# A change to a kernel

A Trainium2 kernel in Tile for eight cores. Each change is traced through the code before it is run; then its result is given, and at the end why.

## The inputs

From the reference program:

~~~python
D_MODEL = 1024
BATCH = 1
SEQ = 512
DEPTH = 2
CHUNK = 64
N_MIXERS = 2
RWKV_HEAD = 64
RWKV_HEADS = D_MODEL // RWKV_HEAD
DECAY_LORA = 64
AAA_LORA = 64
MV_LORA = 32
GATE_LORA = 160
GN_EPS = 64e-5
CONV_WIDTH = 31
FFN_CONV_WIDTH = 3
D_FF = 2816
MEM_TOKENS = 256
XATTN_HEADS = 4
XATTN_HEAD_DIM = D_MODEL // XATTN_HEADS
NORM_EPS = 1e-6
LN_EPS = 1e-5
kernel_name = 'hybrid_rwkv7_conformer_memxattn_trunk'
~~~

The reference program's inputs, by name, type and shape, before any split over the cores:

~~~text
x: bfloat16 [1, 512, 1024]
mem: bfloat16 [1, 256, 1024]
mem_norm_g: bfloat16 [1024]
norm_mix_g: bfloat16 [2, 1024]
norm_xattn_g: bfloat16 [2, 1024]
norm_ffn_g: bfloat16 [2, 1024]
final_norm_g: bfloat16 [1024]
rwkv_mu: bfloat16 [1, 6, 1024]
rwkv_w_r: bfloat16 [1, 1024, 1024]
rwkv_w_k: bfloat16 [1, 1024, 1024]
rwkv_w_v: bfloat16 [1, 1024, 1024]
rwkv_w_o: bfloat16 [1, 1024, 1024]
rwkv_w0: bfloat16 [1, 1024]
rwkv_w1: bfloat16 [1, 1024, 64]
rwkv_w2: bfloat16 [1, 64, 1024]
rwkv_a0: bfloat16 [1, 1024]
rwkv_a1: bfloat16 [1, 1024, 64]
rwkv_a2: bfloat16 [1, 64, 1024]
rwkv_g1: bfloat16 [1, 1024, 160]
rwkv_g2: bfloat16 [1, 160, 1024]
rwkv_k_k: bfloat16 [1, 1024]
rwkv_k_a: bfloat16 [1, 1024]
rwkv_r_k: bfloat16 [1, 16, 64]
rwkv_ln_g: bfloat16 [1, 1024]
rwkv_ln_b: bfloat16 [1, 1024]
rwkv_v0: bfloat16 [0, 1024]
rwkv_v1: bfloat16 [0, 1024, 32]
rwkv_v2: bfloat16 [0, 32, 1024]
conv_w_in: bfloat16 [1, 1024, 2048]
conv_b_in: bfloat16 [1, 2048]
conv_dw: bfloat16 [1, 31, 1024]
conv_dw_b: bfloat16 [1, 1024]
conv_ln_g: bfloat16 [1, 1024]
conv_ln_b: bfloat16 [1, 1024]
conv_w_out: bfloat16 [1, 1024, 1024]
conv_b_out: bfloat16 [1, 1024]
xattn_w_q: bfloat16 [2, 1024, 1024]
xattn_w_kv: bfloat16 [2, 1024, 2048]
xattn_w_o: bfloat16 [2, 1024, 1024]
ffn_w_in: bfloat16 [2, 1024, 5632]
ffn_dw: bfloat16 [2, 3, 5632]
ffn_w_out: bfloat16 [2, 2816, 1024]
~~~

## The kernel

This version passes the check below. Parts that the changes do not touch are left out, as marked.

~~~python
from contextlib import ExitStack
import numpy as np
import ml_dtypes
import concourse.bass as bass
from concourse import mybir
F32 = mybir.dt.float32
BF = mybir.dt.bfloat16
HF = mybir.dt.float16
FR = mybir.dt.float32r
A = mybir.AluOpType
AF = mybir.ActivationFunctionType
AX = mybir.AxisListType
C8 = ("core_a", "core_b", "hbm")
C4 = ("core_a", "core_b")
G8 = [list(range(8))]
EC = float(np.exp(-0.5))
def _dbg(*a):
    pass
def input_shard_spec():
    return {
        "mem": (None, "hbm", None),
        "rwkv_w_r": (None, None, C8),
# ... lines 23 to 59 left out
def kernel(tc, ins, outs):
    nc = tc.nc
    out = outs[0]
    V, S, P, T = nc.vector, nc.scalar, nc.gpsimd, nc.tensor
# ... lines 64 to 66 left out
    ET = mybir.EngineType
    ms_ctx = tc.manual_schedule(engines={ET.Activation, ET.SP, ET.PE, ET.DVE, ET.Pool})
    ctab = nc.inline_tensor(_const_table(), name="ctab")
    NCT = 128 * 5 + 512 + 768 + 128 + 64
    with (
        tc.tile_pool(name="cst", bufs=1) as cp,
        tc.tile_pool(name="big", bufs=3) as bigp,
        tc.tile_pool(name="wrk", bufs=1) as wp,
# ... lines 75 to 78 left out
    ):
        S.preload_act_table_set("natural_log_exp_and_others")
        def dep(inst, prev):
            tc.add_manual_dep(inst.ins, prev.ins.name,
                              mybir.DependencyInfo(mybir.DependencyClass.Sync, mybir.DependencyReason.DATA), reason="gate")
        kp_ = st_l.enter_context(tc.tile_pool(name="wkv", bufs=1))
        ap_ = st_r.enter_context(tc.tile_pool(name="pha", bufs=1, side="right"))
        def ps(nm):
            return pp.tile([128, 512], F32, tag="b", name=nm)
        def psb(nm, dt=HF):
            return pp.tile([128, 1024], dt, tag="b", name=nm)
        def ag(dst, src, pat, kw="repeat"):
            with tc.collective(replica_groups=G8, shared_outs=[dst], sems=1) as cc:
                (recv,) = cc.sems
                inc = cc.remote_dma_broadcast_einops(dst, src, remote_sem=recv, **{kw: pat})
                cc.wait_inc(recv, inc, acquire=[dst])
        def bc(ap, n):
            return ap.unsqueeze(len(ap.shape)).broadcast_to(list(ap.shape) + [n])
        sd = nc.sync.dma_start
        xt = ap_.tile([128, 4, 1024], BF, name="xt")
        xsrc = ins["x"][0].rearrange("(b p) d -> b p d", p=128)
        sd(out=xt[:, 0], in_=xsrc[0])
        CT = cp.tile([128, NCT], BF, name="CT")
# ... lines 102 to 105 left out
        BO = CT[:, 128:256]
        CENT = CT[:, 256:384]
        BOM = CT[:, 384:512]
        ONESD = CT[:, 512:640]
        MA = CT[:, 640:1152]
        LV = [CT[:, 1152 + 128 * l:1152 + 128 * (l + 1)] for l in range(6)]
        LV0T = CT[:, 1920:2048]
        I64 = CT[:, 2048:2112]
        gv = cp.tile([128, 2, 13, 4], BF, name="gv")
# ... lines 115 to 118 left out
        wk0 = ap_.tile([128, 2, 4, 128], BF, name="wk0")
        wr0 = ap_.tile([128, 2, 4, 128], BF, name="wr0")
        wv0 = ap_.tile([128, 2, 4, 128], BF, name="wv0")
        w1w = ap_.tile([128, 2, 4, 64], BF, name="w1w")
        w1a = ap_.tile([128, 2, 4, 64], BF, name="w1a")
        w1g = ap_.tile([128, 2, 4, 160], BF, name="w1g")
        def ldw(t, n):
            sd(out=t[:].rearrange("p a j c -> p a (j c)"), in_=ins[n][0].rearrange("(a p j) c -> p a (j c)", a=2, p=128))
        rows = ap_.tile([48, 128], BF, name="rows")
        V.memset(rows[:], 0.0)
        wag2 = ap_.tile([128, 3, 128], BF, name="wag2")
# ... lines 130 to 138 left out
        sd(out=rows[3:4, :], in_=ins["rwkv_k_a"][:, :])
        ldw(wv0, "rwkv_w_v")
        sd(out=rows[4:5, :], in_=ins["rwkv_ln_g"][:, :])
        sd(out=rows[5:6, :], in_=ins["rwkv_ln_b"][:, :])
# ... lines 143 to 147 left out
        def load_xw(l, pool):
            wq = pool.tile([128, 8, 256], BF, tag="wq", name="wq")
            wk = pool.tile([128, 8, 256], BF, tag="wk", name="wk")
            wv = pool.tile([128, 8, 256], BF, tag="wv", name="wv")
            wo = pool.tile([128, 2, 1024], BF, name="wo")
            h256 = (pid // 2) * 256
            def ld_q():
                for a in range(2):
                    yield sd(out=wq[:, a * 4:a * 4 + 4], in_=ins["xattn_w_q"][l, a * 512:a * 512 + 512].rearrange("(p j) e -> p j e", p=128))
            def ld_kv(t, o_):
                for a in range(2):
                    yield sd(out=t[:, a * 4:a * 4 + 4],
                             in_=ins["xattn_w_kv"][l][a * 512:a * 512 + 512, bass.ds(h256 + o_, 256)].rearrange("(p j) e -> p j e", p=128))
            def ld_o():
                yield sd(out=wo[:], in_=ins["xattn_w_o"][l].rearrange("(c p) d -> p c d", p=128))
            return (wq, wk, wv, wo), (ld_q, lambda: ld_kv(wk, 0), lambda: ld_kv(wv, 1024), ld_o)
        def run_ld(fns, gate=None):
            for fn in fns:
                for d_ in fn():
                    if gate is not None:
                        dep(d_, gate)
        def load_win(l, gate=None):
            win = rp.tile([128, 8, 2, 352], BF, tag="win", name="win")
            for a in range(2):
                for g in range(2):
                    d_ = sd(out=win[:, a * 4:a * 4 + 4, g, :],
                            in_=ins["ffn_w_in"][l][a * 512:a * 512 + 512, bass.ds(pid * 352 + g * 2816, 352)].rearrange("(p j) c -> p j c", p=128))
                    if gate is not None:
                        dep(d_, gate)
            return win
        def load_wout(l, mbs, gate=None, qs=(0, 1, 2, 3), t=None):
            ts = []
            src = ins["ffn_w_out"][l].rearrange("(r q) d -> q r d", r=8)
            for mb in mbs:
                n = min(128, 352 - mb * 128)
                if t is None or len(mbs) > 1:
                    t = rp.tile([128, 8, 1024], BF, tag=f"wout{mb}", name=f"wout{mb}")
                for q in qs:
                    d_ = sd(out=t[0:n, 2 * q:2 * q + 2], in_=src[mb * 128:mb * 128 + n, 2 * q:2 * q + 2])
                    if gate is not None:
                        dep(d_, gate)
                ts.append(t)
            return ts
        wrm = cp.tile([128, 512], BF, name="wrm")
        V.memset(wrm[:], 0.0)
        def warm(n, cols=512):
            pw_ = ps("warm")
            for _ in range(n):
                T.matmul(pw_[:, 0:cols], wrm[:, 0:128], wrm[:, 0:cols], start=True, stop=True)
        warm(10)
        eps6 = cp.tile([128, 1], F32, name="eps6")
        V.memset(eps6[:], 1e-6)
        epsgn = cp.tile([128, 1], F32, name="epsgn")
        V.memset(epsgn[:], 64e-5)
        eps5 = cp.tile([128, 1], F32, name="eps5")
        V.memset(eps5[:], 1e-5)
        b10 = cp.tile([128, 1], F32, name="b10")
        V.memset(b10[:], float(10.0 * np.log(2.0)))
        mhalf = cp.tile([128, 4], F32, name="mhalf")
        V.memset(mhalf[:], -0.5)
        one1 = cp.tile([1, 64], BF, name="one1")
        V.memset(one1[:], 1.0)
        hT = ap_.tile([128, 8, 513], HF, name="hT")
        V.memset(hT[:, :, 0:1], 0.0)
        lpay = ap_.tile([128, 3, 64], HF, name="lpay")
        V.memset(lpay[:, 2, :], 0.0)
        scm = kp_.tile([128, 8, 64], BF, name="scm")
        V.memset(scm[:], 1.0)
        V.memset(scm[:, :, 0:1], 0.0)
        PP = kp_.tile([128, 8, 65], F32, name="PP")
        V.memset(PP[:, :, 0:1], 1.0)
        MB = kp_.tile([128, 8, 128], HF, name="MB")
        V.memset(MB[:, 0:2, :], 0.0)
        BZt = kp_.tile([128, 4, 2, 2, 64], HF, name="BZt")
        KZt = kp_.tile([128, 4, 2, 2, 64], HF, name="KZt")
        GT = kp_.tile([128, 8, 2, 64], HF, name="GT")
        HH = kp_.tile([128, 8, 2, 64], F32, name="HH")
        for t in (BZt, KZt, GT, HH):
            P.memset(t[:], 0.0)
        idh = cp.tile([128, 128], HF, name="idh")
        idf = cp.tile([128, 128], F32, name="idf")
        PM = cp.tile([128, 2, 64], F32, name="PM")
        ssA = wp.tile([128, 4], F32, name="ssA")
        rsA = wp.tile([128, 4], F32, name="rsA")
        junk = wp.tile([128, 1024], BF, name="junk")
        junk2 = ap_.tile([128, 1024], BF, tag="t2k", name="junk2")
        def sq_act(b):
            S.activation(junk[:], xt[:, b], AF.Square, accum_out=ssA[:, b:b + 1])
        def sq_dve(b):
            V.scalar_tensor_tensor(junk2[:], xt[:, b], 1.0, xt[:, b], A.mult, A.mult, accum_out=ssA[:, b:b + 1])
        def rsq(b):
            S.activation(rsA[:, b:b + 1], ssA[:, b:b + 1], AF.Ln, bias=eps6[:], scale=1.0 / 1024.0)
            S.activation(rsA[:, b:b + 1], rsA[:, b:b + 1], AF.Exp, scale=-0.5)
        def scl(b):
            V.tensor_scalar(xt[:, b].bitcast(HF), xt[:, b], rsA[:, b:b + 1], None, A.mult)
        def tpo(b):
            hb = xt[:, b].bitcast(HF).rearrange("p (a f j) -> p a f j", a=2, j=4)
            tp = psb(f"tpA{b}")
            for a in range(2):
                for j in range(4):
                    kc = a * 4 + j
                    T.transpose(tp[:, kc * 128:kc * 128 + 128], hb[:, a, :, j], idh[:])
            return tp
        def evA(b, tp, cpy):
            cpy(hT[:, :, 1 + b * 128:1 + b * 128 + 128], tp[:].rearrange("p (k t) -> p k t", k=8))
        sq_act(0)
        rsq(0)
        V.tensor_copy(idh[:], ident)
        sq_dve(1)
        sq_act(2)
        rsq(1)
        rsq(2)
        scl(0)
        tp0 = tpo(0)
        sq_dve(3)
        scl(1)
        scl(2)
        evA(0, tp0, S.copy)
        rsq(3)
        S.preload_act_table_set("exp_and_others")
        warm(2)
        tp1 = tpo(1)
        scl(3)
        evA(1, tp1, S.copy)
        warm(1)
        tp2 = tpo(2)
        evA(2, tp2, V.tensor_copy)
        tp3 = tpo(3)
        gf = cp.tile([128, 2, 13, 4], F32, name="gf")
        gmu = ap_.tile([128, 2, 6, 4], F32, name="gmu")
        gm1 = ap_.tile([128, 2, 6, 4], F32, name="gm1")
        P.tensor_copy(gf[:, :, 0:2], gv[:, :, 0:2])
        P.tensor_copy(gf[:, :, 7:13], gv[:, :, 7:13])
        g0b = gf[:, :, 0:1, :].broadcast_to([128, 2, 6, 4])
        P.tensor_tensor(gmu[:], gf[:, :, 7:13], g0b, A.mult)
        P.tensor_tensor(gm1[:], g0b, gmu[:], A.subtract)
        wsc = {}
        for nm, t, mi_ in (("k", wk0, 2), ("r", wr0, 0)):
            prv = ap_.tile([128, 8, 128], HF, name=f"wp_{nm}")
            for a in range(2):
                P.tensor_tensor(prv[:, a * 4:a * 4 + 4], t[:, a], bc(gmu[:, a, mi_, :], 128), A.mult)
            for a in range(2):
                if nm != "v":
                    P.tensor_tensor(t[:, a].bitcast(HF), t[:, a], bc(gm1[:, a, mi_, :], 128), A.mult)
            wsc[nm] = (t[:].bitcast(HF).rearrange("p a j c -> p (a j) c"), prv)
        evA(3, tp3, V.tensor_copy)
        _dbg(nc, "hT", hT[:, :, 1:513])
        xw0, xl0 = load_xw(0, ap_)
        sd(out=wag2[0:64, 0, :], in_=ins["rwkv_w2"][0])
        sd(out=wag2[64:128, 0, :], in_=ins["rwkv_a2"][0])
        sd(out=xt[:, 0], in_=ins["mem"][0])
        sd(out=CT[:, 256:], in_=ctab[:, 256:])
        sd(out=xt[:, 1], in_=ins["mem_norm_g"][:].partition_broadcast(128))
        memt = xt[:, 0]
        gmem = xt[:, 1]
        def proj(nm, mid=None):
            p_ = ps(f"pj_{nm}")
            cur, prv = wsc[nm]
            for kc in range(8):
                T.matmul(p_[:], prv[:, kc, :], hT[:, kc, 0:512], start=kc == 0, stop=False)
            for kc in range(8):
                if kc == (2 if nm == "r" else 5) and mid:
                    mid()
                T.matmul(p_[:], cur[:, kc, :], hT[:, kc, 1:513], start=False, stop=kc == 7)
            return p_
        own = ap_.tile([128, 8, 65], HF, name="own")
        V.tensor_copy(own[:], hT[:, :, bass.ds(pid * 64, 65)])
        xx = ap_.tile([128, 8, 64], HF, name="xx")
        V.tensor_tensor(xx[:], own[:, :, 0:64], own[:, :, 1:65], A.subtract)
        og = ap_.tile([128, 8, 64], HF, name="og")
        mix = {nm: ap_.tile([128, 8, 64], HF, name=f"mx_{nm}") for nm in "wag"}
        for kc in range(8):
            S.activation(og[:, kc], own[:, kc, 1:65], AF.Copy, scale=gf[:, kc // 4, 0, kc % 4:kc % 4 + 1])
        for kc in range(4):
            S.activation(mix["a"][:, kc], xx[:, kc], AF.Copy, scale=gmu[:, 0, 4, kc:kc + 1])
        for nm, i, parts in (("w", 1, (0, 1)), ("g", 5, (0, 1)), ("a", 4, (1,))):
            for a in parts:
                V.tensor_tensor(mix[nm][:, a * 4:a * 4 + 4], xx[:, a * 4:a * 4 + 4], bc(gmu[:, a, i, :], 64), A.mult)
        for nm in "wga":
            V.tensor_tensor(mix[nm][:], mix[nm][:], og[:], A.add)
        pk = proj("k")
        pv_ps = psb("pv_ps", BF)
        T.transpose(pv_ps[:, 0:48], rows[:], ident[0:48, 0:48])
        pv = cp.tile([128, 48], F32, name="pv")
        V.tensor_copy(pv[:], pv_ps[:, 0:48])
        w0h = cp.tile([128, 4], F32, name="w0h")
        V.tensor_scalar(w0h[:, 2:3], pv[:, 2:3], -1.0, None, A.mult)
        V.tensor_scalar(w0h[:, 0:2], pv[:, 0:2], 0.5, None, A.mult)
        V.tensor_scalar(w0h[:, 3:4], pv[:, 3:4], 0.5, None, A.mult)
        V.tensor_copy(idf[:], ident)
        V.tensor_tensor(PM[:, 0], ident[:, 0:64], ident[:, 64:128], A.add)
        V.tensor_scalar(PM[:, 1], PM[:, 0], 1.0 / 1024.0, None, A.mult)
        V.tensor_scalar(PM[:, 0], PM[:, 0], 1.0 / 1024.0, None, A.mult)
        ka1 = cp.tile([128, 1], F32, name="ka1")
        V.tensor_scalar(ka1[:], w0h[:, 3:4], -1.0, 1.0, A.mult, A.add)
        l1a = ps("l1a")
        l1g = ps("l1g")
        for kc in range(8):
            T.matmul(l1a[0:64, 0:64], w1w[:, kc // 4, kc % 4, :], mix["w"][:, kc, :], start=kc == 0, stop=kc == 7)
        for kc in range(8):
            T.matmul(l1a[64:128, 0:64], w1a[:, kc // 4, kc % 4, :], mix["a"][:, kc, :], start=kc == 0, stop=kc == 7)
        for kc in range(8):
            T.matmul(l1g[:, 0:64], w1g[:, kc // 4, kc % 4, 0:128], mix["g"][:, kc, :], start=kc == 0, stop=kc == 7)
        for kc in range(8):
            l1i = T.matmul(l1g[0:32, 64:128], w1g[:, kc // 4, kc % 4, 128:160], mix["g"][:, kc, :], start=kc == 0, stop=kc == 7)
        sqk = kp_.tile([128, 512], BF, tag="s1", name="sqk")
        S.activation(sqk[:], pk[:], AF.Square, scale=w0h[:, 2:3])
        kkn = kp_.tile([128, 512], F32, tag="f1", name="kkn")
        ssk = ps("ssk")
        T.matmul(ssk[:], BO, sqk[:], start=True, stop=True)
        S.activation(lpay[0:64, 1, :], l1a[0:64, 0:64], AF.Tanh)
        tg = ap_.tile([128, 2, 64], F32, name="tg")
        S.activation(tg[:, 0], l1g[:, 0:64], AF.Tanh, scale=0.5)
        S.activation(tg[0:32, 1], l1g[0:32, 64:128], AF.Tanh, scale=0.5)
        S.copy(lpay[64:128, 1, :], l1a[64:128, 0:64])
        rk_ = kp_.tile([128, 512], F32, tag="f2", name="rk_")
        V.tensor_scalar(lpay[:, 0, :], tg[:, 0], 0.5, 0.5, A.mult, A.add)
        V.tensor_scalar(lpay[0:32, 2, :], tg[0:32, 1], 0.5, 0.5, A.mult, A.add)
        V.tensor_scalar(rk_[:], ssk[:], 1e-24, None, A.max)
        V.tensor_scalar(kkn[:], pk[:], w0h[:, 2:3], None, A.mult)
        lall = ap_.tile([128, 8, 3, 64], HF, name="lall")
        prv = ap_.tile([128, 8, 128], HF, name="wp_v")
        with tc.collective(replica_groups=G8, shared_outs=[lall[:]], sems=1) as cc:
            inc = cc.remote_dma_broadcast_einops(lall[:], lpay[:], remote_sem=cc.sems[0], repeat="R p c f -> S p R c f")
            for a in range(2):
                P.tensor_tensor(prv[:, a * 4:a * 4 + 4], wv0[:, a], bc(gmu[:, a, 3, :], 128), A.mult)
            cc.wait_inc(cc.sems[0], inc, acquire=[lall[:]])
        ssm = wp.tile([128, 2], F32, name="ssm")
        V.scalar_tensor_tensor(junk[:], memt, 1.0, memt, A.mult, A.mult, accum_out=ssm[:, 0:1])
        for a in range(2):
            V.tensor_tensor(wv0[:, a].bitcast(HF), wv0[:, a], bc(gm1[:, a, 3, :], 128), A.mult)
        wsc["v"] = (wv0[:].bitcast(HF).rearrange("p a j c -> p (a j) c"), prv)
        S.preload_act_table_set("natural_log_exp_and_others")
        S.activation(rk_[:], rk_[:], AF.Ln, scale=float(2.0 ** 20))
        S.activation(rk_[:], rk_[:], AF.Exp, scale=-0.5, bias=b10[:])
        S.preload_act_table_set("exp_and_others")
        k_bf = kp_.tile([128, 512], HF, tag="s4", name="k_bf")
        an = kp_.tile([128, 512], HF, name="an")
        V.tensor_tensor(an[:], kkn[:], rk_[:], A.mult)
        V.tensor_scalar(ssm[:, 1:2], ssm[:, 0:1], 1.0 / 1024.0, 1e-6, A.mult, A.add)
        P.tensor_tensor(ssm[:, 0:1], ssm[:, 1:2], mhalf[:, 0:1], A.pow)
        mb_ = ap_.tile([128, 2, 128, 4], HF, tag="t2k", name="mb_")
        mbf = mb_[:].rearrange("p a f j -> p (a f j)")
        zw = ps("zw")
        za = ps("za")
        zwi = []
        def zwa():
            zwi.append(T.matmul(zw[:], wag2[0:64, 0, :], lall[0:64, :, 1, :], start=True, stop=True))
            T.matmul(za[:], wag2[64:128, 0, :], lall[64:128, :, 1, :], start=True, stop=True)
        pr = proj("r", zwa)
        r_bf = kp_.tile([128, 512], HF, name="r_bf")
        sd(out=wag2[:, 1, :], in_=ins["rwkv_g2"][0, 0:128])
        sd(out=wag2[0:32, 2, :], in_=ins["rwkv_g2"][0, 128:160])
        run_ld(xl0[0:1], l1i)
        run_ld(xl0[1:4], zwi[0])
        for a in range(2):
            sd(out=gv[:, a, 2:4], in_=ins["norm_xattn_g"][:, a * 512:a * 512 + 512].rearrange("l (p j) -> p l j", p=128))
        xown = cp.tile([128, 512], BF, name="xown")
        for a in range(2):
            sd(out=xown[a * 64:a * 64 + 64, :], in_=ins["x"][0][bass.ds(pid * 64, 64), a * 512:a * 512 + 512])
        w_o = bigp.tile([128, 8, 1024], BF, tag="big", name="w_o")
        for q in range(4):
            sd(out=w_o[:, 2 * q:2 * q + 2], in_=ins["rwkv_w_o"][0].rearrange("(r p) d -> p r d", p=128)[:, 2 * q:2 * q + 2])
        gown = cp.tile([128, 4, 512], BF, name="gown")
        for i, g_ in enumerate((ins["norm_ffn_g"][0], ins["norm_mix_g"][1], ins["norm_ffn_g"][1], ins["final_norm_g"])):
            for a in range(2):
                sd(out=gown[a * 64:a * 64 + 64, i, :], in_=g_[a * 512:a * 512 + 512].partition_broadcast(64))
        fdr = wp.tile([12, 352], BF, name="fdr")
        for l in range(2):
            for g in range(2):
                sd(out=fdr[l * 6 + g * 3:l * 6 + g * 3 + 3, :],
                   in_=ins["ffn_dw"][l][:, bass.ds(pid * 352 + g * 2816, 352)])
        lgb = cp.tile([128, 2, 8], BF, name="lgb")
        sd(out=lgb[:, 0], in_=ins["conv_ln_g"][0].rearrange("(r p) -> p r", p=128))
        sd(out=lgb[:, 1], in_=ins["conv_ln_b"][0].rearrange("(r p) -> p r", p=128))
        tw = kp_.tile([128, 512], F32, tag="f1", name="tw")
        S.activation(tw[:], zw[:], AF.Tanh, bias=w0h[:, 0:1], scale=0.5)
        ta = kp_.tile([128, 512], HF, tag="s5", name="ta")
        S.activation(ta[:], za[:], AF.Tanh, bias=w0h[:, 1:2], scale=0.5)
        S.copy(k_bf[:], pk[:])
        S.copy(r_bf[:], pr[:])
        V.tensor_scalar(tw[:], tw[:], -0.5 * EC, -0.5 * EC, A.mult, A.add)
        L = kp_.tile([128, 512], F32, tag="f2", name="L")
        V.tensor_tensor_scan(L[:], scm[:].rearrange("p c t -> p (c t)"), tw[:], 0.0, A.mult, A.add)
        c3 = lambda ap: ap.rearrange("p (c t) -> p c t", c=8)
        Pinv = kp_.tile([128, 512], F32, name="Pinv")
        S.activation(PP[:, :, 1:65], c3(L[:]), AF.Exp)
        S.activation(Pinv[:], L[:], AF.Exp, scale=-1.0)
        PC = PP[:, :, 64:65]
        _dbg(nc, "P", PP[:, :, 1:65])
        an_a = kp_.tile([128, 512], HF, tag="s3", name="an_a")
        V.tensor_scalar(an_a[:], ta[:], -0.5, -0.5, A.mult, A.add)
        bvec = kp_.tile([128, 512], HF, tag="s2", name="bvec")
        V.tensor_tensor(bvec[:], an[:], an_a[:], A.mult)
        bt = kp_.tile([128, 512], FR, name="bt")
        kt = kp_.tile([128, 512], FR, name="kt")
        AR = kp_.tile([128, 4, 2, 128], FR, name="AR")
        q4 = lambda ap: ap.rearrange("p (c q) t -> p c q t", c=4)
        arv = lambda i: AR[:, :, i, :].rearrange("p c (q t) -> p c q t", q=2)
        fac = kp_.tile([128, 512], HF, tag="s1", name="fac")
        P.tensor_scalar(fac[:], ta[:], w0h[:, 3:4], ka1[:], A.mult, A.add)
        kp = kp_.tile([128, 512], HF, tag="kp", name="kp")
        P.tensor_tensor(kp[:], k_bf[:], fac[:], A.mult)
        P.tensor_tensor(arv(1), q4(c3(r_bf[:])), q4(PP[:, :, 1:65]), A.mult)
        V.tensor_tensor(arv(0), q4(c3(an[:])), q4(PP[:, :, 0:64]), A.mult)
        V.tensor_tensor(bt[:], bvec[:], Pinv[:], A.mult)
        P.tensor_tensor(kt[:], kp[:], Pinv[:], A.mult)
        V.scalar_tensor_tensor(mbf, memt, ssm[:, 0:1], gmem, A.mult, A.mult)
        v_bf = kp_.tile([128, 512], HF, name="v_bf")
        bh = kp_.tile([128, 512], HF, tag="s5", name="bh")
        kh = kp_.tile([128, 512], HF, name="kh")
        rkp = kp_.tile([128, 512], HF, name="rkp")
        dPC = kp_.tile([128, 8, 64], HF, name="dPC")
        g_bf = kp_.tile([128, 512], HF, name="g_bf")
        def xpre_q(l, xw, copy=True):
            wq = xw[0]
            wqT = wp.tile([128, 2, 8, 128], BF, name="wqT")
            fs = []
            for ec in range(2):
                tq = psb(f"tq{l}{ec}", BF)
                for kc in range(8):
                    T.transpose(tq[:, kc * 128:kc * 128 + 128], wq[:, kc, ec * 128:ec * 128 + 128], ident)
                fs.append(lambda ec=ec, tq=tq: S.copy(wqT[:, ec].rearrange("p k t -> p (k t)"), tq[:]))
                if copy:
                    fs[-1]()
            return wqT if copy else (wqT, fs)
        def xpre_kv(l, xw, parts=((0, 0), (0, 1), (1, 0), (1, 1)), pkv=None):
            if pkv is None:
                pkv = ps(f"pkv{l}")
            for i, ec in parts:
                for kc in range(8):
                    T.matmul(pkv[:, (2 * i + ec) * 128:(2 * i + ec) * 128 + 128], xw[1 + i][:, kc, ec * 128:ec * 128 + 128],
                             memT[:, kc, :], start=kc == 0, stop=kc == 7)
            if (1, 1) not in parts:
                return pkv
            kvT = wp.tile([128, 4, 128], HF, name="kvT")
            S.copy(kvT[:].rearrange("p c m -> p (c m)"), pkv[:])
            return kvT
        def xpre_a(l, wqT, kvT, parts=(0, 1), Ao=None, dve=False):
            if Ao is None:
                Ao = wp.tile([128, 8, 128], HF, name="Ao")
            for a in parts:
                pA = ps(f"pA{l}{a}")
                for j in range(4):
                    kc = a * 4 + j
                    for ec in range(2):
                        T.matmul(pA[:, j * 128:j * 128 + 128], wqT[:, ec, kc, :], kvT[:, ec, :], start=ec == 0, stop=ec == 1)
                if dve:
                    V.tensor_tensor(Ao[:, a * 4:a * 4 + 4], pA[:].rearrange("p (j m) -> p j m", j=4), bc(gx[:, a, l, :], 128), A.mult)
                    continue
                for j in range(4):
                    S.activation(Ao[:, a * 4 + j], pA[:, j * 128:j * 128 + 128], AF.Copy, scale=gx[:, a, l, j:j + 1])
            return Ao
        def xpre_b(l, xw, kvT):
            wo = xw[3]
            Bo = wp.tile([128, 1024], HF, name="Bo")
            for a in range(2):
                pB = ps(f"pB{l}{a}")
                for ec in range(2):
                    T.matmul(pB[:], kvT[:, 2 + ec, :], wo[:, ec, a * 512:a * 512 + 512], start=ec == 0, stop=ec == 1)
                S.copy(Bo[:, a * 512:a * 512 + 512], pB[:])
            return Bo
        AB = kp_.tile([128, 2, 4, 2, 128], HF, name="AB")
        AK = kp_.tile([128, 2, 4, 2, 128], HF, name="AK")
        AZt = kp_.tile([128, 4, 2, 2, 64], HF, name="AZt")
        Vt = kp_.tile([128, 4, 2, 64], HF, name="Vt")
        m4 = MA.rearrange("p (c a t) -> p c a t", c=2, a=2)
        def amat_mm(g, src):
            pb2 = [ps(f"a{g}{h}") for h in range(2)]
            for c in (2 * g, 2 * g + 1):
                for h in range(2):
                    hs = slice(h * 64, h * 64 + 64)
                    T.matmul(pb2[h][:, (c % 2) * 256:(c % 2) * 256 + 256], src[hs, c * 128:c * 128 + 128],
                             AR[hs, c].rearrange("p a t -> p (a t)"), start=True, stop=True)
            return [p_[:].rearrange("p (c a t) -> p c a t", c=2, a=2) for p_ in pb2]
        aktmp = [kp_.tile([128, 2, 2, 128], F32, tag="aktmp", bufs=2, name="aktmp")[:] for _ in range(2)]
        aktmp += [w_[:, 4 * b:4 * b + 4].bitcast(F32).rearrange("p k e -> p (k e)").rearrange("p (c a t) -> p c a t", c=2, a=2)
                  for w_ in xw0[0:2] for b in range(2)]
        def amat_k(g):
            p4 = amat_mm(g, kt)
            for h in range(2):
                t_ = aktmp[2 + 2 * g + h]
                S.copy(t_, p4[h])
                P.tensor_tensor(AK[:, h, 2 * g:2 * g + 2], t_, m4, A.mult)
        pab, pnm = [], []
        def b_products():
            pab.extend(amat_mm(g, bt) for g in range(2))
            pnm.extend(ps(f"pnm{h}") for h in range(2))
            for h in range(2):
                hs = slice(h * 64, h * 64 + 64)
                for c in range(4):
                    T.matmul(pnm[h][:, c * 128:c * 128 + 128], AR[hs, c, 0, :], bt[hs, c * 128:c * 128 + 128], start=True, stop=True)
        pvv = proj("v", b_products)
        for h in range(2):
            for g in range(2):
                V.tensor_tensor(AB[:, h, 2 * g:2 * g + 2, 0, :], pab[g][h][:, :, 0, :], m4[:, :, 0, :], A.mult)
        abt = []
        for g in range(2):
            t_ = aktmp[g]
            for h in range(2):
                S.copy(t_[:, h], pab[g][h][:, :, 1, :])
            abt.append(t_)
        S.copy(v_bf[:], pvv[:])
        BR = cp.tile([128, 128], BF, name="BR")
        V.tensor_scalar(BR[:], BO, pv[:, 7:8], None, A.mult)
        t1 = ps("t1")
        for c in range(4):
            T.transpose(t1[:, c * 128:c * 128 + 128], AR[:, c, 0, :].bitcast(F32), idf[:])
        S.copy(AZt[:, :, :, 0, :].rearrange("p c h j -> p (c h) j"), t1[:].rearrange("p (m j) -> p m j", m=8))
        wqT0 = xpre_q(0, xw0, False)
        wqT0[1][0]()
        TT = [kp_.tile([128, 4, 128], HF, name=f"TT{g}") for g in range(2)]
        TD = [kp_.tile([128, 4, 128], HF, name=f"TD{g}") for g in range(2)]
        WW = [kp_.tile([128, 4, 128], HF, name=f"WW{g}") for g in range(2)]
        mb4 = lambda m: m.unsqueeze(1).broadcast_to([128, 4, 128])
        fl = lambda t: t.rearrange("p i t -> p (i t)")
        def mm_w(g, l):
            pw = ps(f"pw{l}{g}")
            for i in range(4):
                T.matmul(pw[:, i * 128:i * 128 + 128], AB[:, g, i, 0, :], TT[g][:, i, :], start=True, stop=True)
            return pw
        def ev_w(g, l, pw, dst):
            V.tensor_tensor(dst[g][:], pw[:].rearrange("p (i t) -> p i t", i=4), mb4(LV[l]), A.mult)
        for g in range(2):
            P.tensor_tensor(TD[g][:], AB[:, g, :, 0, :], mb4(LV0T), A.mult)
            P.tensor_tensor(TD[g][:], TD[g][:], mb4(ident), A.add)
        P.tensor_tensor(c3(bh[:]), c3(bt[:].bitcast(F32)), PC.broadcast_to([128, 8, 64]), A.mult)
        P.tensor_tensor(c3(kh[:]), c3(kt[:].bitcast(F32)), PC.broadcast_to([128, 8, 64]), A.mult)
        for g in range(2):
            ev_w(g, 0, pnm[g], TT)
            V.tensor_tensor(TT[g][:], TT[g][:], mb4(ident), A.add)
        gx = cp.tile([128, 2, 2, 4], F32, name="gx")
        P.tensor_scalar(gx[:], gv[:, :, 2:4], 1.0 / 16.0, None, A.mult)
        pws = [mm_w(0, 1)]
        memT = wp.tile([128, 8, 128], HF, name="memT")
        tpm = psb("tpM")
        for a in range(2):
            for j in range(4):
                kc = a * 4 + j
                T.transpose(tpm[:, kc * 128:kc * 128 + 128], mb_[:, a, :, j], idh[:])
        S.copy(memT[:].rearrange("p k m -> p (k m)"), tpm[:])
        wqT0[1][1]()
        pws.append(mm_w(1, 1))
        t2 = psb("t2")
        for c in range(4):
            T.transpose(t2[:, c * 128:c * 128 + 128], v_bf[:, c * 128:c * 128 + 128], idh[:])
        for g in range(2):
            ev_w(g, 1, pws[g], WW)
        side = {}
        def s_a(a, dve=False):
            side["Ao"] = xpre_a(0, wqT0[0], side["kv"], (a,), side.get("Ao"), dve)
        def s_b():
            side["Bo"] = xpre_b(0, xw0, side["kv"])
        def s_t(src, dst, nm, cpy=S.copy):
            t_ = psb(nm)
            for c in range(4):
                T.transpose(t_[:, c * 128:c * 128 + 128], src[:, c * 128:c * 128 + 128], idh[:])
            for q in range(2):
                qs = slice(q * 64, q * 64 + 64)
                cpy(dst[qs, :, :, q, :].rearrange("p c h j -> p (c h) j"), t_[qs, 0:512].rearrange("p (m j) -> p m j", m=8))
        def s_z():
            pz = ps("pz")
            for c in range(4):
                for h in range(2):
                    m = 2 * c + h
                    T.matmul(pz[:, m * 64:m * 64 + 64], AK[:, h, c, 0, :], Vt[:, c, h, :], start=True, stop=True)
            S.copy(AZt[:, :, :, 1, :].rearrange("p c h j -> p (c h) j"), pz[:].rearrange("p (m j) -> p m j", m=8))
        def s_p():
            for g in range(2):
                for h in range(2):
                    P.tensor_tensor(AB[:, h, 2 * g:2 * g + 2, 1, :], abt[g][:, h], m4[:, :, 1, :], A.mult)
            P.tensor_tensor(dPC[:], I64.unsqueeze(1).broadcast_to([128, 8, 64]), PC.broadcast_to([128, 8, 64]), A.mult)
            P.tensor_tensor(rkp[:], r_bf[:], kp[:], A.mult)
        def s_kv(part):
            side["kv"] = xpre_kv(0, xw0, (part,), side.get("kv"))
        def s_v():
            S.copy(Vt[:].rearrange("p c h j -> p (c h j)"), t2[:, 0:512])
# ... lines 625 to 629 left out
        def s_g():
            zg = ps("zg")
            T.matmul(zg[:], wag2[:, 1, :], lall[:, :, 0, :], start=True, stop=False)
            T.matmul(zg[:], wag2[:, 2, :], lall[:, :, 2, :], start=False, stop=True)
            return lambda: S.copy(g_bf[:], zg[:])
        def u_t(g, l):
            if l == 5:
                return
            pt = ps(f"pt{l}{g}")
            for i in range(4):
                T.matmul(pt[:, i * 128:i * 128 + 128], TD[g][:, i, :], WW[g][:, i, :], start=True, stop=True)
            V.tensor_tensor(fl(TT[g][:]), pt[:], fl(TT[g][:]), A.add)
        def u_d(g, l):
            pd = ps(f"pd{l}{g}")
            for i in range(4):
                sl = pd[:, i * 128:i * 128 + 128]
                T.matmul(sl, WW[g][:, i, :], TD[g][:, i, :], start=True, stop=False)
                T.matmul(sl, ident, TD[g][:, i, :], start=False, stop=True)
            S.copy(fl(TD[g][:]), pd[:])
        def u_w(g, l):
            if l < 5:
                ev_w(g, l + 1, mm_w(g, l + 1), WW)
# ... lines 652 to 666 left out
        rp = st_r.enter_context(tc.tile_pool(name="wo", bufs=1, side="right", reuse_waits="tile"))
        win0 = load_win(0)
        wout0 = load_wout(0, (0,))
        bon = kp_.tile([128, 512], HF, tag="s3", name="bon")
        lgt = kp_.tile([128, 512], HF, tag="s4", name="lgt")
        TATV = kp_.tile([128, 4, 2, 2, 64], HF, name="TATV")
# ... lines 673 to 681 left out
        Aall = bigp.tile([128, 8, 8, 128], HF, tag="big", name="Aall")
        Ball = bigp.tile([128, 8, 1024], HF, tag="big", name="Ball")
        AB0 = (Aall, Ball)
        yT = wp.tile([128, 8, 64], HF, name="yT")
# ... lines 686 to 697 left out
        HS = [slice(0, 64), slice(64, 128)]
# ... lines 699 to 716 left out
        def step(c, mid=None):
            pm = ps(f"pm{c}")
            i_ = T.matmul(pm[:, 0:128], GT[:, c].rearrange("p h j -> p (h j)"), MB[:, c, :], start=True, stop=True)
            if c == 1:
                wout0.extend(load_wout(0, (1,), i_, (0,)))
            if mid:
                mid()
            V.tensor_tensor(MB[:, c + 1, :], pm[:, 0:128], HH[:, c].rearrange("p h j -> p (h j)"), A.add)
        pbon = ps("pbon")
        T.matmul(pbon[:], BR[:], rkp[:], start=True, stop=True)
        bnt = kp_.tile([128, 512], HF, tag="s5", name="bnt")
        S.copy(bnt[:], pbon[:])
        step(1)
        R2 = kp_.tile([128, 512], HF, name="R2")
# ... lines 731 to 736 left out
        y0 = kp_.tile([128, 512], F32, tag="f2", name="y0")
        S.copy(y0[:], py0[:])
        S.preload_act_table_set("natural_log_exp_and_others")
        yo = wp.tile([128, 8, 64], HF, name="yo")
        yof = yo[:].rearrange("p c t -> p (c t)")
        pyh, pch, rg, yb = {}, {}, {}, {}
        ybt = kp_.tile([128, 512], HF, tag="s1", name="ybt")
        sqt = kp_.tile([128, 512], BF, tag="s2", name="sqt")
        rgt = kp_.tile([128, 512], F32, tag="f1", name="rgt")
        ynt = kp_.tile([128, 512], HF, tag="kp", name="ynt")
        HQ = [slice(0, 256), slice(256, 512)]
        def y_mm(q):
            pyh[q] = ps(f"py{q}")
            for c in range(4):
                ck = 4 * q + c
                T.matmul(pyh[q][:, c * 64:c * 64 + 64], MB[:, ck, :], R2[:, ck * 64:ck * 64 + 64], start=True, stop=True)
        def y_b(q):
            yb[q] = ybt[:, HQ[q]]
            V.tensor_tensor(yb[q], pyh[q][:, 0:256], y0[:, q * 256:q * 256 + 256], A.add)
            pch[q] = ps(f"pc{q}")
            T.matmul(pch[q][:, 0:256], CENT, yb[q], start=True, stop=True)
        def y_v(q):
            sq_ = sqt[:, HQ[q]]
            V.tensor_tensor(ynt[:, HQ[q]], pch[q][:, 0:256], lgt[:, HQ[q]], A.mult)
            pv_ = ps(f"pvar{q}")
            T.matmul(pv_[:, 0:256], BOM, sq_, start=True, stop=True)
            rg[q] = rgt[:, HQ[q]]
            S.activation(rg[q], pv_[:, 0:256], AF.Ln, bias=epsgn[:])
            S.activation(rg[q], rg[q], AF.Exp, scale=-0.5)
        def y_o(q):
            qs = slice(q * 256, q * 256 + 256)
            yn = ynt[:, HQ[q]]
            V.tensor_tensor(yn, yn, rg[q], A.mult)
            V.tensor_tensor(yof[:, qs], yn, bon[:, qs], A.add)
        pBs = [ps(f"pB0{a}") for a in range(2)]
        Bo = wp.tile([128, 1024], HF, name="Bo")
        def b_mm(a, ec):
            T.matmul(pBs[a][:], side["kv"][:, 2 + ec, :], xw0[3][:, ec, a * 512:a * 512 + 512], start=ec == 0, stop=ec == 1)
# ... lines 775 to 798 left out
        xres = cp.tile([128, 512], F32, name="xres")
        onesf = cp.tile([128, 128], F32, name="onesf")
        P.memset(onesf[:], 1.0)
        def sumsq(tag):
            ss = wp.tile([128, 1], F32, name="ss")
            S.activation(junk[:, 0:512], xres[:], AF.Square, accum_out=ss[:])
            return ss
        def rs_own(tag, ss):
            pss = ps(f"pss{tag}")
            T.matmul(pss[:, 0:1], PM[:].rearrange("p a t -> p (a t)"), ss[:], start=True, stop=True)
            rs = wp.tile([128, 1], F32, name="rs")
            S.activation(rs[:], pss[:, 0:1], AF.Ln, bias=eps6[:])
            S.activation(rs[:], rs[:], AF.Exp, scale=-0.5)
            return rs
        def tok_mm(p_, lhs_list, rhs_fn, extra=None):
            n = len(lhs_list)
            for i, l_ in enumerate(lhs_list):
                for a in range(2):
                    T.matmul(p_[a * 64:a * 64 + 64, :], l_(a), rhs_fn(i, a), start=i == 0, stop=(i == n - 1) and extra is None)
            if extra is not None:
                for a in range(2):
                    T.matmul(p_[a * 64:a * 64 + 64, :], extra[0], extra[1](a), start=False, stop=True)
        def xpose4(src_fn, nm, dt=HF):
            tp = psb(nm, dt)
            for j in range(4):
                T.transpose(tp[:, j * 128:j * 128 + 128], src_fn(j), ident if dt == BF else idh[:])
            return tp[:, 0:512].rearrange("p (j q) -> p j q", j=4)
        def xattn(l, AB_):
            Aall, Ball = AB_
            xT = []
            xhi = lt.tile([128, 128, 4], BF, name="xb0")
            xlo = lt.tile([128, 128, 4], BF, name="xb1")
# ... lines 831 to 834 left out
            for i in range(2):
                xT.append(lt.tile([128, 4, 128], BF, name=f"xT{i}"))
# ... lines 837 to 850 left out
            mx = [lt.tile([128, 1], F32, name=f"mx{h_}") for h_ in H2]
            nb = [lt.tile([128, 1], F32, name=f"nb{h_}") for h_ in H2]
            sm = [lt.tile([128, 1], F32, name=f"sm{h_}") for h_ in H2]
            pe = [lt.tile([128, 256], HF, name=f"pe{h_}") for h_ in H2]
            pT = [lt.tile([128, 2, 128], HF, name=f"pT{h_}") for h_ in H2]
            po = ps(f"po{l}")
            rl = [0, 1, 4, 5, 2, 3, 6, 7]
            def pv_mm(h_):
                for i in range(4 * h_, 4 * h_ + 4):
                    r = rl[i]
                    for a in range(2):
                        T.matmul(po[a * 64:a * 64 + 64, :], pT[h_][:, r % 2, (r // 4) * 64:(r // 4) * 64 + 64],
                                 Ball[:, r, a * 512:a * 512 + 512], start=i == 0, stop=i == 7)
# ... lines 864 to 880 left out
        def norm_gather(tag, gi, late=None):
            ss = sumsq(tag)
            xb = lt.tile([128, 128, 4], BF, name="xb0")
            V.tensor_tensor(xb[:].rearrange("p f j -> p (f j)"), xres[:], gown[:, gi, :], A.mult)
            dg = lt.tile([128, 64], F32, name="dg")
# ... lines 886 to 889 left out
            rsT = lt.tile([128, 64], F32, name="rsT")
            S.activation(rsT[:], prs[:, 0:64], AF.Ln, bias=eps6[:])
            S.activation(rsT[:], rsT[:], AF.Exp, scale=-0.5)
            hTo = lt.tile([128, 2, 4, 64], HF, name="hTo")
            V.tensor_tensor(hTo[:].rearrange("p a j t -> p j a t"), tp.rearrange("p j (a t) -> p j a t", a=2),
                            rsT[:].unsqueeze(1).unsqueeze(1).broadcast_to([128, 4, 2, 64]), A.mult)
            hA = lt.tile([128, 8, 8, 64], HF, tag="hA", name="hA")
# ... lines 897 to 900 left out
            def cast(i, s_, **kw):
                return cc.remote_dma_broadcast_einops(ds[i], s_, remote_sem=cc.sems[i], **(kw or dict(repeat="R p f -> S p R f")))
            def wait(i, n):
                cc.wait_inc(cc.sems[i], n, acquire=[ds[i]])
# ... lines 905 to 911 left out
        fdw = cp.tile([128, 3, 12], F32, name="fdw")
# ... lines 913 to 919 left out
        def ffn(l, win, wout, hA, mid):
            NB = [128, 128, 96]
            us = [lt.tile([128, 8, 64], HF, tag="fu", bufs=3, name="u") for _ in NB]
            uts = [lt.tile([128, 8, 64], HF, tag="uT", bufs=3, name="uT") for _ in NB]
            P.memset(us[2][96:128], 0.0)
            w_ = lambda mb, g, k: fdw[0:NB[mb], mb, l * 6 + g * 3 + k:l * 6 + g * 3 + k + 1]
            def up_mm(p_, mb, g, hs):
                for kc in range(8):
                    mm = T.matmul(p_, win[:, kc, g, mb * 128:mb * 128 + NB[mb]], hs(kc), start=kc == 0, stop=kc == 7)
                    if mb == 0 and g == 0 and kc == 0:
                        mid(0, mm)
            def taps(acc, p_, mb, g):
                n, m = NB[mb], acc.shape[1]
                V.scalar_tensor_tensor(acc[0:n, 1:], p_[0:n, 0:m - 1], w_(mb, g, 1), acc[0:n, 1:], A.mult, A.add)
                V.scalar_tensor_tensor(acc[0:n, 2:], p_[0:n, 0:m - 2], w_(mb, g, 0), acc[0:n, 2:], A.mult, A.add)
            with tc.collective(replica_groups=G8, shared_outs=[t[:] for t in uts], sems=3) as cc:
                inc = {}
                def send(mb):
                    inc[mb] = cc.remote_dma_broadcast_einops(uts[mb][:], us[mb][:], remote_sem=cc.sems[mb], rearrange="R p S f -> S p R f")
                def recv(mb):
                    cc.wait_inc(cc.sems[mb], inc[mb], acquire=[uts[mb][:]])
                for mb in range(3):
                    n = NB[mb]
                    cv = []
                    for g in range(2 if mb < 2 else 1):
                        p_ = ps(f"fi{l}{mb}{g}")
                        up_mm(p_[0:n, :], mb, g, lambda kc: hA[:, :, kc, :])
                        acc = lt.tile([128, 512], F32, tag="facc", bufs=3, name="acc")
# ... lines 948 to 950 left out
                    sg = lt.tile([128, 512], F32, tag="fsg", bufs=2, name="sg")
# ... lines 952 to 957 left out
                aq = [lt.tile([128, 256], F32, tag=f"facq{q}", name="acc") for q in range(2)]
# ... lines 959 to 994 left out
        lt = st_l.enter_context(tc.tile_pool(name="late", bufs=1, reuse_waits="tile"))
# ... lines 996 to 1004 left out
        xw1, xl1 = load_xw(1, lt)
        run_ld(xl1, gi)
        load_wout(0, (1,), gi, (1, 2, 3), wout0[1])
        cwi = lt.tile([128, 8, 2, 128], BF, name="cwi")
# ... lines 1009 to 1014 left out
        bout = lt.tile([1, 1024], BF, tag="wv", name="bout")
        sd(out=bout[:], in_=ins["conv_b_out"][:, :])
        cwo = bigp.tile([128, 8, 1024], BF, tag="big", name="cwo")
        side1 = {}
        def mid0(i, g0):
            if i == 0:
                wout0.extend(load_wout(0, (2,), g0))
                for a in range(2):
                    for g in range(2):
                        dep(sd(out=cwi[:, a * 4:a * 4 + 4, g, :],
                               in_=ins["conv_w_in"][0][a * 512:a * 512 + 512, bass.ds(pid * 128 + g * 1024, 128)].rearrange("(p j) c -> p j c", p=128)), g0)
                return
            for q in range(4):
                dep(sd(out=cwo[:, 2 * q:2 * q + 2], in_=ins["conv_w_out"][0].rearrange("(r p) d -> p r d", p=128)[:, 2 * q:2 * q + 2]), g0)
# ... lines 1029 to 1031 left out
        Aall1 = bigp.tile([128, 8, 8, 128], HF, tag="big", name="Aall")
        Ball1 = bigp.tile([128, 8, 1024], HF, tag="big", name="Ball")
        AB1 = (Aall1, Ball1)
        ucT = lt.tile([128, 8, 64], HF, name="ucT")
# ... lines 1036 to 1042 left out
        NPE = 24
        diag = lt.tile([128, NPE, 128], BF, name="diag")
        dwb = cp.tile([128, 32], BF, name="dwb")
        V.tensor_copy(dwb[:, 0:31], pv[:, 10:41])
        for j in range(0, NPE, 8):
            n = min(8, NPE - j)
            V.tensor_tensor(diag[:, j:j + n, :], ident.unsqueeze(1).broadcast_to([128, n, 128]), bc(dwb[:, j:j + n], 128), A.mult)
        lgx = lt.tile([128, 2, 8, 64], HF, tag="wq", name="lgx")
        for i in range(2):
            V.tensor_copy(lgx[:, i], bc(lgb[:, i], 64))
        warm(8)
        sig = lt.tile([128, 512], F32, name="sig")
        up = lt.tile([128, 542], HF, name="up")
        V.memset(up[:, 0:30], 0.0)
        cacc = lt.tile([128, 512], F32, tag="fsg", bufs=2, name="cacc")
        uc = lt.tile([128, 8, 64], HF, name="uc")
        ucf = uc[:].rearrange("p c t -> p (c t)")
        CQ = [slice(0, 256), slice(256, 512)]
        cps = {}
        def c_in(q):
            for g in (1, 0):
                p_ = cps[g] = ps(f"ci{g}{q}")
                for kc in range(8):
                    T.matmul(p_[:, 0:256], cwi[:, kc, g, :], hA[:, 4 * q:4 * q + 4, kc, :], start=kc == 0, stop=kc == 7)
            S.activation(sig[:, CQ[q]], cps[1][:, 0:256], AF.Sigmoid, bias=pv[:, 9:10])
            V.scalar_tensor_tensor(up[:, 30 + q * 256:286 + q * 256], cps[0][:, 0:256], pv[:, 8:9], sig[:, CQ[q]], A.add, A.mult)
        def c_tap(q, js):
            for j in js:
                src, sc = up[:, j + q * 256:j + q * 256 + 256], pv[:, 10 + j:11 + j]
                if j == NPE:
                    V.tensor_scalar(cacc[:, CQ[q]], src, sc, pv[:, 6:7], A.mult, A.add)
                else:
                    V.scalar_tensor_tensor(cacc[:, CQ[q]], src, sc, cacc[:, CQ[q]], A.mult, A.add)
        pdw = {}
        def c_pe(q):
            pdw[q] = ps(f"pdw{q}")
            for j in range(NPE):
                m_ = T.matmul(pdw[q][:, 0:256], diag[:, j, :], up[:, j + q * 256:j + q * 256 + 256], start=j == 0, stop=j == NPE - 1)
                if q == 0 and j == 0:
                    side1["win"] = load_win(1, m_)
# ... lines 1083 to 1104 left out
        xc = lt.tile([128, 8, 64], HF, name="xc")
        V.tensor_tensor(xc[:], ucT[:], pmn[:, 0:64].unsqueeze(1).broadcast_to([128, 8, 64]), A.subtract)
        sqc = lt.tile([128, 8, 64], HF, name="sqc")
# ... lines 1108 to 1112 left out
        rln = lt.tile([128, 64], F32, name="rln")
        S.activation(rln[:], pvr[:, 0:64], AF.Ln, bias=eps5[:])
        rlh = lt.tile([128, 64], HF, name="rlh")
# ... lines 1116 to 1118 left out
        scv = lt.tile([128, 8, 64], HF, name="scv")
# ... lines 1120 to 1140 left out
        fo = lt.tile([128, 512], BF, name="fo")
        fall = [lt.tile([128, 8, 256], BF, tag=("wq", "wk")[q], name=f"fall{q}") for q in range(2)]
# ... lines 1143 to 1155 left out
~~~

## The check

Each version is built for the chip and then run in the instruction-level simulator with its race detector on. The run must end, and the outputs must be finite and agree with the reference within bounds. A version can fail by a data race, a semaphore race, a deadlock, NaN or inf, wrong values, a read of memory that it has not written, or a refusal by the build. The simulator fills memory that was never written with NaN and refuses most reads of bytes that still belong to an earlier tile. Tile gives a tile its slot at its first write; tiles of one tag take their slots in the order in which the code first writes them, while other ready work may be reordered; a deadlock over slots is found when the kernel is built.

## Change 1, to the kernel above

~~~diff
--- before.py
+++ after.py
@@ -374,16 +374,16 @@
             cc.wait_inc(cc.sems[0], inc, acquire=[lall[:]])
         ssm = wp.tile([128, 2], F32, name="ssm")
         V.scalar_tensor_tensor(junk[:], memt, 1.0, memt, A.mult, A.mult, accum_out=ssm[:, 0:1])
-        for a in range(2):
-            V.tensor_tensor(wv0[:, a].bitcast(HF), wv0[:, a], bc(gm1[:, a, 3, :], 128), A.mult)
         wsc["v"] = (wv0[:].bitcast(HF).rearrange("p a j c -> p (a j) c"), prv)
         S.preload_act_table_set("natural_log_exp_and_others")
         S.activation(rk_[:], rk_[:], AF.Ln, scale=float(2.0 ** 20))
         S.activation(rk_[:], rk_[:], AF.Exp, scale=-0.5, bias=b10[:])
+        an = kp_.tile([128, 512], HF, name="an")
+        V.tensor_tensor(an[:], kkn[:], rk_[:], A.mult)
+        for a in range(2):
+            V.tensor_tensor(wv0[:, a].bitcast(HF), wv0[:, a], bc(gm1[:, a, 3, :], 128), A.mult)
         S.preload_act_table_set("exp_and_others")
         k_bf = kp_.tile([128, 512], HF, tag="s4", name="k_bf")
-        an = kp_.tile([128, 512], HF, name="an")
-        V.tensor_tensor(an[:], kkn[:], rk_[:], A.mult)
         V.tensor_scalar(ssm[:, 1:2], ssm[:, 0:1], 1.0 / 1024.0, 1e-6, A.mult, A.add)
         P.tensor_tensor(ssm[:, 0:1], ssm[:, 1:2], mhalf[:, 0:1], A.pow)
         mb_ = ap_.tile([128, 2, 128, 4], HF, tag="t2k", name="mb_")
@@ -398,8 +398,7 @@
         r_bf = kp_.tile([128, 512], HF, name="r_bf")
         sd(out=wag2[:, 1, :], in_=ins["rwkv_g2"][0, 0:128])
         sd(out=wag2[0:32, 2, :], in_=ins["rwkv_g2"][0, 128:160])
-        run_ld(xl0[0:1], l1i)
-        run_ld(xl0[1:4], zwi[0])
+        run_ld(xl0, zwi[0])
         for a in range(2):
             sd(out=gv[:, a, 2:4], in_=ins["norm_xattn_g"][:, a * 512:a * 512 + 512].rearrange("l (p j) -> p l j", p=128))
         xown = cp.tile([128, 512], BF, name="xown")
~~~

### Trace

1. Inventory.
   - Hunk 1a removes the two-trip loop that scales `wv0` in place by `gm1[:, a, 3, :]` from ahead of `wsc["v"] = ...`.
   - Hunk 1b puts `an = kp_.tile(...)` and `an = kkn * rk_` right after the Exp on `rk_`, then the `wv0` loop, all ahead of `S.preload_act_table_set("exp_and_others")`.
   - Hunk 1c removes the old `an` lines after `k_bf`.
   - Hunk 2 replaces `run_ld(xl0[0:1], l1i)` and `run_ld(xl0[1:4], zwi[0])` with `run_ld(xl0, zwi[0])`. It touches SP loads into `wq`, and `wk`, `wv`, `wo` as before.

2. Is `wsc["v"]` now built from unscaled data? The line `wsc["v"] = (wv0[:].bitcast(HF).rearrange(...), prv)` makes an access pattern and traces no instruction. Its reader is `proj("v", b_products)`, traced long after both trips of the moved loop. For a=0 the write covers `wv0[:, 0]`, and for a=1 `wv0[:, 1]`, together [128, 2, 4, 128]. All eight `cur[:, kc, :]` slices are therefore written as HF before the first matmul that reads them.

3. Could the in-place scaling overtake the Pool reads of raw BF `wv0`? Those are `P.tensor_tensor(prv[:, a * 4:a * 4 + 4], wv0[:, a], ...)` inside the collective block, traced before both the old and the new loop position. The write-after-read edge is from Pool to Vector on `wv0[:, a]`. Tile tracks it by tile access, and the move only makes the write later. Both operands and the output are of 2-byte elements in the same bytes with equal steps, and the multiplication is unaltered.

4. Does `an` read finished values? `kkn` is written by `V.tensor_scalar(kkn[:], pk[:], w0h[:, 2:3], ...)`. `rk_` is written by the `A.max` line on Vector, then by Ln and Exp in place on Scalar. The moved multiplication is traced after that Exp, so it reads the inverse norm and not the sum or its logarithm. It needs a Scalar-to-Vector wait, which Tile generates from the read of `rk_`.

5. Can Vector waiting earlier for Exp close a cycle? Vector order is now: `junk`/`ssm`, `an`, `wv0` trip 0, `wv0` trip 1, `ssm[:, 1:2]`. Scalar order is: Tanhs and copy into `lpay`, table load, Ln, Exp, table load, and later the `tw` Tanh. Ln needs `rk_` from Vector's `A.max`, which precedes `junk`. Exp needs `b10`, set at the start. Neither needs anything that Vector does after `an`. Pool's `pow` needs `ssm[:, 1:2]`, which followed `an` in the old order too. The waits run one way only.

6. Does the slot order change? `an` has its own name as tag in `kp_`, with bufs=1. `k_bf` has tag `s4`, whose only other printed user is the later `lgt`. Moving the creation of `an` ahead of `k_bf` leaves the order of first writes within every tag unchanged. Tags `f1` (`kkn`, then `tw`) and `f2` (`rk_`, then `L`) still have their last early reader, `an`, traced ahead of `tw` and `L`. No size changes.

7. Table sets: on Scalar the sequence stays load, Ln, Exp, load. The Vector instructions placed between do not run on that queue, so Ln and Exp still find `natural_log_exp_and_others`.

8. Hunk 2: does `zwi[0]` exist at that line? `proj("r", zwa)` calls `mid()` once, at kc=2 of the second loop, and the append happens then. The call stands above `run_ld`. `xl0` has four functions; `ld_q` yields two DMAs, each `ld_kv` two, and `ld_o` one, so all seven get a gate that exists. `l1i` is still assigned and is merely unused here.

9. Does holding the `wq` loads back block SP for something that `zwi[0]` needs? That matmul reads `wag2[0:64, 0, :]`, loaded by an `sd` traced well above, and `lall`, whose broadcast and wait are traced above too. SP already stopped at the same gate for `wk`. Now two loads more stand behind it, with nothing between the two old calls. No printed line before `zwi[0]` reads `wq`.

10. Was `l1i` guarding bytes of `wq`? `wq` is a tile of `ap_` with tag `wq`, and no earlier printed tile of `ap_` has that tag. Its readers are `xpre_q(0, xw0, False)`, and the scratch views `aktmp[2:]` lie over `wq` and `wk`. All are traced after the loads, so each is ordered against the DMA's completion. The caller of `amat_k` is left out, but the trace position of the loads is the same. A later gate starts them later and makes no access earlier.

11. Weighing: no arithmetic, tag order or semaphore pairing changes. The riskiest new access is the earlier `an` multiplication reading `rk_`; it is closed by the Exp line traced directly above it. The forecast is that the version passes, with only timing altered.

Verdict before the run: it passes the check (chance of passing: 95 in 100).

### Result

The version passed the check.

## Why change 1 passed

A near version produced NaN or inf:

~~~text
concourse.bass_interp.WorkerFailure: Worker process crashed during simulation: 1 (exit code 1), 2 (exit code 1), 3 (exit code 1), 4 (exit code 1), 5 (exit code 1), 6 (exit code 1), 7 (exit code 1), 8 (exit code 1)
Worker 1 raised bass_rust.NonfiniteError: WW0_610 has 63 nonfinite elements, 0.384521484375%
(The other workers' errors are in this exception's `raised`, and on stderr.)
~~~

From that version to this one:

~~~diff
--- before.py
+++ after.py
@@ -375,12 +375,12 @@
         ssm = wp.tile([128, 2], F32, name="ssm")
         V.scalar_tensor_tensor(junk[:], memt, 1.0, memt, A.mult, A.mult, accum_out=ssm[:, 0:1])
+        wsc["v"] = (wv0[:].bitcast(HF).rearrange("p a j c -> p (a j) c"), prv)
+        S.preload_act_table_set("natural_log_exp_and_others")
+        S.activation(rk_[:], rk_[:], AF.Ln, scale=float(2.0 ** 20))
+        S.activation(rk_[:], rk_[:], AF.Exp, scale=-0.5, bias=b10[:])
         an = kp_.tile([128, 512], HF, name="an")
         V.tensor_tensor(an[:], kkn[:], rk_[:], A.mult)
         for a in range(2):
             V.tensor_tensor(wv0[:, a].bitcast(HF), wv0[:, a], bc(gm1[:, a, 3, :], 128), A.mult)
-        wsc["v"] = (wv0[:].bitcast(HF).rearrange("p a j c -> p (a j) c"), prv)
-        S.preload_act_table_set("natural_log_exp_and_others")
-        S.activation(rk_[:], rk_[:], AF.Ln, scale=float(2.0 ** 20))
-        S.activation(rk_[:], rk_[:], AF.Exp, scale=-0.5, bias=b10[:])
         S.preload_act_table_set("exp_and_others")
         k_bf = kp_.tile([128, 512], HF, tag="s4", name="k_bf")
~~~

The easiest place to break was the moved `V.tensor_tensor(an[:], kkn[:], rk_[:], A.mult)`. Its operand `rk_` holds three things in turn: first the clamped sum of squares from `V.tensor_scalar(rk_[:], ssk[:], 1e-24, None, A.max)`, then, after Ln in place, the logarithm of that sum scaled by 2^20, and at last, after Exp in place, the inverse square root. Tile takes dependencies from trace order, so the multiplication reads what the lines traced above it wrote. Here `S.activation(rk_[:], rk_[:], AF.Exp, scale=-0.5, bias=b10[:])` stands above it, and `kkn` is normalised.

In the near version `an` stood above Ln and Exp. Tile ordered it after the `A.max` line, and the message reports no race, but it multiplied `kkn` by the raw sum; the inverse root was written afterwards, too late for `an`. `an` feeds `bvec` and `AR`, hence `bt`, `pab`, `AB`, `pnm`, `TT`. `mm_w` multiplies `AB` with `TT` into `WW`, an HF tile, and `u_t` and `u_d` compound the growth over levels. The message names `WW0_610` with 63 nonfinite elements; overflow in that chain is the likely route, since the message gives neither value nor instruction. The deciding rule, tracing order sets which value is read, comes from Tile's dependency tracking.

The `wv0` loop stays above `proj("v", b_products)`, and the merged `run_ld(xl0, zwi[0])` stays below the `proj("r", zwa)` that fills `zwi`.

The trace in hindsight. Step 4 decided it: it put the `an` multiplication after Exp, so that it reads "the inverse norm and not the sum or its logarithm". The near version read exactly that sum and failed. One statement is false. Step 3 says "Both operands and the output are of 2-byte elements"; `gm1` is declared `F32`, so the broadcast operand has 4-byte elements. Only `wv0` and its HF view have 2 bytes, which is what the in-place write needs, so the conclusion stands. The seven gated loads recount as 2+2+2+1. Step 10 mentions the left-out caller of `amat_k`, but its argument rests on trace position. The pass settles the simulator's view of the later `wq` loads and the build's view of the slot order; a run on a chip is not run.

To carry over. When moving the reader of a tile that is rewritten in place, check which of the tile's successive values the new position reads: a correctly synchronised read of an earlier value raises no race and shows only in the numbers.
